# A change to a kernel

A Trainium2 kernel in raw Bass. Each change is traced through the code before it is run; then its result is given, and at the end why.

## The inputs

From the reference program:

~~~python
D_MODEL = 1024
BATCH = 1
SEQ = 512
DEPTH = 1
HEAD_DIM = 64
N_ATTN_HEADS = 8
ATTN_WIDTH = N_ATTN_HEADS * HEAD_DIM
N_CONV_GROUPS = 8
CONV_WIDTH = D_MODEL - ATTN_WIDTH
CONV_K = 3
IN_WIDTH = 3 * ATTN_WIDTH + 3 * CONV_WIDTH
DILATED_BRANCHES = ((128, 1), (512, 4), (2048, 16))
MAX_HALF = max(w // 2 for w, _ in DILATED_BRANCHES)
Q_BLOCK = 128
N_EXPERTS = 32
TOP_K = 4
D_FF = D_MODEL
SWIGLU_ALPHA = 1.702
SWIGLU_LIMIT = 7.0
EXPERT_BLOCK = 256
RMS_EPS = 1e-5
NEG_INF = -1e30
kernel_name = "hybrid_dilated_attn_shortconv_moe_encoder"
_drawn_inputs = setup_inputs
def setup_inputs(seed: int = 0) -> dict:
    key = jax.random.key(seed)
    ks = jax.random.split(key, 16)
    f32 = jnp.float32
    def gain(k, n):
        return jnp.ones((DEPTH, n), f32) + 0.02 * jax.random.normal(k, (DEPTH, n), f32)
    return {
        "x": jax.random.normal(ks[0], (BATCH, SEQ, D_MODEL), f32),
        "mix_norm_g": gain(ks[1], D_MODEL),
        "w_in": jax.random.normal(ks[2], (DEPTH, D_MODEL, IN_WIDTH), f32) * D_MODEL ** -0.5,
        "conv_w": jax.random.normal(ks[3], (DEPTH, CONV_K, CONV_WIDTH), f32) * CONV_K ** -0.5,
        "attn_out_norm_g": gain(ks[4], ATTN_WIDTH),
        "conv_out_norm_g": gain(ks[5], CONV_WIDTH),
        "w_out": jax.random.normal(ks[6], (DEPTH, D_MODEL, D_MODEL), f32) * D_MODEL ** -0.5,
        "ffn_norm_g": gain(ks[7], D_MODEL),
        "w_router": jax.random.normal(ks[8], (DEPTH, D_MODEL, N_EXPERTS), f32) * D_MODEL ** -0.5,
        "b_router": 0.01 * jax.random.normal(ks[9], (DEPTH, N_EXPERTS), f32),
        "w_gate_up": jax.random.normal(ks[10], (DEPTH, N_EXPERTS, D_MODEL, 2 * D_FF), f32) * D_MODEL ** -0.5,
        "b_gate_up": 0.01 * jax.random.normal(ks[11], (DEPTH, N_EXPERTS, 2 * D_FF), f32),
        "w_down": jax.random.normal(ks[12], (DEPTH, N_EXPERTS, D_FF, D_MODEL), f32) * D_FF ** -0.5,
        "b_down": 0.01 * jax.random.normal(ks[13], (DEPTH, N_EXPERTS, D_MODEL), f32),
        "final_norm_g": jnp.ones((D_MODEL,), f32) + 0.02 * jax.random.normal(ks[14], (D_MODEL,), f32),
    }
def setup_inputs(seed=0):
    import zlib
    import numpy as np
    out = dict(_drawn_inputs(seed))
    spreads = {}
    factors = {'b_gate_up': 8.0, 'b_down': 8.0, 'final_norm_g': 2.873}
    for name, (base, spread) in spreads.items():
        noise = np.random.default_rng([zlib.crc32(name.encode()), seed]).standard_normal(out[name].shape)
        drawn = base * np.exp(spread * noise) if base else spread * noise
        out[name] = __import__('jax').numpy.asarray(drawn.astype(out[name].dtype))
    for name, factor in factors.items():
        out[name] = (out[name] * factor).astype(out[name].dtype)
    return out
~~~

## The kernel

This version passes the check below. Parts that the changes do not touch are left out, as marked.

~~~python
from contextlib import ExitStack
import math
import concourse.bass as bass
from concourse import mybir
P = 128
F32 = mybir.dt.float32
F32R = mybir.dt.float32r
I32 = mybir.dt.int32
U32 = mybir.dt.uint32
ALU = mybir.AluOpType
ACT = mybir.ActivationFunctionType
AX = mybir.AxisListType
SEQ, D_MODEL = 512, 1024
TT = SEQ // P
KD = D_MODEL // P
HEADS, HEAD_DIM = 8, 64
# ... lines 17 to 21 left out
D_FF = D_MODEL
EPS = 1e-5
LIMIT, ALPHA = 7.0, 1.702
CHUNK = 2048
RAW_FRONT, SPLIT_FRONT = 4, 2
RAW = 12
GU_CHUNKS = D_MODEL // P
DN_CHUNKS = D_FF // (2 * P)
JOB = GU_CHUNKS + DN_CHUNKS
IN_FLIGHT = 3
BODY = 1
TURNS = BODY * JOB // RAW
FIRST = 2
TILE = 96
# ... lines 36 to 41 stand in the diff
NONE = 65535
MASKED = -1e30
def front_chunks():
# ... lines 45 to 53 left out
def build(nc, x, mix_norm_g, w_in, conv_w, attn_out_norm_g, conv_out_norm_g, w_out, ffn_norm_g,
          w_router, b_router, w_gate_up, b_gate_up, w_down, b_down, final_norm_g, out):
    chunks = front_chunks()
    N_IN = len(chunks)
    N_FRONT = N_IN + D_MODEL // (2 * P)
    tiles_of = [TT if c[0] == "v" else 2 for c in chunks]
    first_tile = [sum(tiles_of[:i]) for i in range(N_IN + 1)]
# ... lines 61 to 63 left out
    ctx = ExitStack()
    def sb(name, shape, dt=F32):
        return ctx.enter_context(nc.sbuf_tensor(name, shape, dt))
    def sem(name):
        return ctx.enter_context(nc.semaphore(name))
    def overlay(offset, *tensors):
        with ExitStack() as c:
            if offset:
                c.enter_context(nc.sbuf_tensor(f"before_{tensors[0][0]}", [P, offset // 4], F32))
            got = [c.enter_context(nc.sbuf_tensor(n, s, d)) for n, s, d in tensors]
        return got if len(got) > 1 else got[0]
    with ctx:
        raw01 = sb("raw01", [P, RAW_FRONT, CHUNK])
        with ExitStack() as front_only:
            hi01 = front_only.enter_context(nc.sbuf_tensor("hi01", [P, SPLIT_FRONT, CHUNK], F32R))
            lo01 = front_only.enter_context(nc.sbuf_tensor("lo01", [P, SPLIT_FRONT, CHUNK], F32R))
        raw_g = sb("raw_g", [P, 2 * SPLIT_FRONT, CHUNK])
# ... lines 81 to 100 left out
        w_r = sb("w_r", [P, KD, E])
        b_r = sb("b_r", [P, E])
        K, W = 1024, 896
        merged = overlay(0, ("merged", [P, KD, SEQ], F32))
        sq_x = overlay(0, ("sq_x", [P, D_MODEL], F32))
        xnT_hi, xnT_lo = overlay(16 * K, ("xnT_hi", [P, KD, SEQ], F32R), ("xnT_lo", [P, KD, SEQ], F32R))
        qk_hi, qk_lo = overlay(48 * K, ("qk_hi", [P, 2, 2, SEQ], F32R), ("qk_lo", [P, 2, 2, SEQ], F32R))
        v_sb = overlay(64 * K, ("v_sb", [P, TT, AW], F32))
        x_sb = overlay(64 * K, ("x_sb", [P, TT, D_MODEL], F32))
        probs, pT = overlay(80 * K, ("probs", [P, TT, SEQ], F32), ("pT", [P, 2, TT, SEQ], F32))
        diff, step4, step16, seen, seen_b, seen_c = overlay(
            80 * K, ("diff", [P, W], I32), ("step4", [P, W], I32), ("step16", [P, W], I32),
            ("seen", [P, W], F32), ("seen_b", [P, W], F32), ("seen_c", [P, W], F32))
        absd, log_m, bias_h, gb_sb, gc_sb, u_sb, z_sb, sq_sb, tap = overlay(
            104 * K, ("absd", [P, W], F32), ("log_m", [P, W], F32), ("bias_h", [P, 2, W], F32),
            ("gb_sb", [P, SEQ], F32), ("gc_sb", [P, SEQ], F32), ("u_sb", [P, 2, SEQ], F32),
            ("z_sb", [P, SEQ + 2], F32), ("sq_sb", [P, 2, SEQ], F32), ("tap", [P, SEQ], F32))
        mT_hi, mT_lo = overlay(16 * K, ("mT_hi", [P, KD, SEQ], F32R), ("mT_lo", [P, KD, SEQ], F32R))
        x1 = overlay(48 * K, ("x1", [P, TT, D_MODEL], F32))
        x1T = overlay(64 * K, ("x1T", [P, KD, SEQ], F32))
        xn = x1
        sq_x1 = overlay(126 * K, ("sq_x1", [P, D_MODEL], F32))
        pick_1, chosen_p = overlay(64 * K, ("pick_1", [P, TT, TILE], F32), ("chosen_p", [P, TT, TOPK, E], F32))
        pick, iota_n = overlay(28 * K, ("pick", [P, TT, TILE], F32), ("iota_n", [P, TILE], F32))
        empty = overlay(88 * K, ("empty", [P, ROWS // P * 4], U32))
        (logits, top_v, top_i, top_f, gexp, gsum, chosen, mask, rank, dest_f, dest, entry,
         iota_e, base_e, before, cnt_f, token, token_1) = overlay(
            92 * K, ("logits", [P, TT, E], F32), ("top_v", [P, TT, 8], F32), ("top_i", [P, TT, 8], U32),
# ... lines 129 to 133 left out
            ("token", [P, TT], F32), ("token_1", [P, TT], F32))
        raw_b = overlay(32 * K, ("raw_b", [P, 2, CHUNK], F32))
        raw_f = overlay(0, ("raw_f", [P, 2, CHUNK], F32))
# ... lines 137 to 148 stand in the diff
        params_loaded = sem("params_loaded")
        g_mix_loaded = sem("g_mix_loaded")
        front_loaded = [sem(f"front_loaded{i}") for i in range(RAW_FRONT)]
# ... lines 152 to 186 left out
        b_gu_loaded, b_dn_loaded = sem("b_gu_loaded"), sem("b_dn_loaded")
        b_gu_spread, b_dn_spread = sem("b_gu_spread"), sem("b_dn_spread")
        w_loaded = [sem(f"w_loaded{i}") for i in range(RAW)]
        w_used = sem("w_used")
        gather_list_loaded, x_gathered = sem("gather_list_loaded"), sem("x_gathered")
        x_got_cleared = sem("x_got_cleared")
# ... lines 193 to 199 stand in the diff
        sum_loaded = [sem(f"sum_loaded{t}") for t in range(TT)]
        ss_f_ready, var_f_ready, std_f_ready = sem("ss_f_ready"), sem("var_f_ready"), sem("std_f_ready")
        rstd_f_ready, out_ready, out_stored = sem("rstd_f_ready"), sem("out_ready"), sem("out_stored")
        def raw_slot(m):
            for ring in (raw01, raw_a, raw_d, raw_b, raw_e, raw_c):
                if m < ring.shape[1]:
                    return ring[:, m, :]
                m -= ring.shape[1]
        def gu_chunk(n, i):
            return i if n == 0 else n * JOB - DN_CHUNKS + i
        def dn_chunk(n, i):
            return n * JOB + 2 * GU_CHUNKS + i
        def last_dn_chunk(i):
            return FIRST * JOB - DN_CHUNKS + i
        def later(first, b, step):
            return first if isinstance(b, int) and b == 0 else b * step + first
        assert BODY * JOB == TURNS * RAW
        def expert(j):
            return j % E if isinstance(j, int) else j & (E - 1)
        def round_(j):
            return j // E if isinstance(j, int) else j >> (E.bit_length() - 1)
        def fixed(eng, value):
            return value if isinstance(value, int) else eng.snap(eng.to_reg(value))
        def job_no(eng, n, b):
            return fixed(eng, later(n, b, BODY))
        def turns_of(eng, b):
            return [fixed(eng, later(16 * (turn + 1), b, 16 * TURNS)) for turn in range(TURNS + 2)]
        def is_split(i):
            return next(c[0] for n, c in enumerate(chunks) if i < first_tile[n + 1]) == "qk"
        def conv_tile(c):
            return [t for i in range(N_IN) if chunks[i][0] == "conv" for t in range(first_tile[i], first_tile[i + 1])][c]
# ... lines 231 to 234 left out
        def first_half(ring, n):
            return ring[:, 0, :].rearrange("p (k two n) -> p k two n", k=KD, two=2)[:, :, n, :]
        def bodies(eng):
            eng.wait_ge(extra_ready, 1)
            extra = eng.value_load(extra_sb[0:1, 0:1], min_val=0, max_val=ROUNDS - 1)
            jobs = extra * E + (E - FIRST + BODY - 1)
            return eng.snap(jobs if BODY == 1 else (jobs * 171) >> 9)
        def wait_used(eng, s):
            if s < N_IN:
                eng.wait_ge(proj_ready, first_tile[s + 1])
            elif (s - N_IN) % 2 == 0:
                eng.wait_ge(mix_half_used, (s - N_IN) // 2 + 1)
            else:
                eng.wait_ge(mix_ready, 2 * TT * ((s - N_IN) // 2 + 1))
        block = ctx.enter_context(nc.Block())
        @block.sync
        def _(sp):
            for t in range(TT):
                sp.dma_start(x_sb[:, t, :], x[0, t * P:(t + 1) * P, :]).then_inc(x_loaded[t], 16)
            w_in_v = w_in[0].rearrange("(k p) n -> p k n", p=P)
            for s in range(N_FRONT):
                if s >= RAW_FRONT:
                    sp.wait_ge(front_hi, s - RAW_FRONT + 1)
                    sp.wait_ge(front_lo, s - RAW_FRONT + 1)
                slot = raw01[:, s % RAW_FRONT, :]
                for n in range(2):
                    if s < N_IN:
                        c = chunks[s][1 + n]
                        src = w_in_v[:, :, c * P:(c + 1) * P]
                        dst = slot.rearrange("p (k two n) -> p k two n", k=KD, two=2)[:, :, n, :]
                    else:
                        c = 2 * (s - N_IN) + n
                        src, dst = w_out[0, c * P:(c + 1) * P, :], slot[:, n * D_MODEL:(n + 1) * D_MODEL]
                    sp.dma_start(dst, src).then_inc(first_loaded[n] if s == 0 else front_loaded[s % RAW_FRONT], 16)
            def load_gu(e, i, m, b, turns):
                wait_slot(m, b, turns)
# ... lines 271 to 278 stand in the diff
                if m >= RAW:
                    sp.wait_ge(w_used, used)
                    return
                if m < RAW_FRONT:
                    s = N_IN + m
                    sp.wait_ge(front_hi, s + 1)
                    sp.wait_ge(front_lo, s + 1)
                elif m == RAW_FRONT:
                    sp.wait_ge(conv_ready, NC_)
                    sp.wait_ge(sq_attn_summed, NA)
                    sp.wait_ge(sq_conv_summed, NC_)
                    sp.wait_ge(scores_taken, HEADS * TT)
                elif m == RAW_FRONT + 2:
                    sp.wait_ge(lists_emptied, 16)
                elif m == RAW_FRONT + 3:
                    wait_used(sp, N_FRONT - 1)
                elif m == RAW_FRONT + 5:
                    sp.wait_ge(ss_1_ready, TT)
                elif m == RAW_FRONT + 6:
                    sp.wait_ge(router_ready, TT)
            def job(n, b=0):
                j, turns = job_no(sp, n, b), turns_of(sp, b)
                e, before_e = fixed(sp, expert(j)), fixed(sp, expert(j - 1))
                for i in range(GU_CHUNKS):
                    load_gu(e, i, gu_chunk(n, i), b, turns)
                for i in range(DN_CHUNKS):
                    load_dn(before_e, i, dn_chunk(n - 1, i), b, turns)
            for i in range(GU_CHUNKS):
                load_gu(0, i, i, 0, turns_of(sp, 0))
            job(1)
            count = bodies(sp)
            with sp.Fori(0, count) as b:
                for n in range(FIRST, FIRST + BODY):
                    job(n, b)
            turns = turns_of(sp, count)
            last_e = fixed(sp, expert(later(FIRST - 1, count, BODY)))
            for i in range(DN_CHUNKS):
                load_dn(last_e, i, last_dn_chunk(i), count, turns)
            sp.wait_ge(extra_ready, 1)
            sp.wait_ge(lists_ready, 16 * TT * TOPK)
            sp.dma_start(g_fin_row[:, :], final_norm_g.partition_broadcast(P)).then_inc(g_fin_loaded, 16)
            stored, used = (fixed(sp, later(FIRST * n, count, BODY * n)) for n in (16, JOB))
            sp.wait_ge(y_stored, stored)
            sp.wait_ge(w_used, used)
            for t in range(TT):
                sp.dma_start(raw01[:, t, 0:D_MODEL], sum_rows[t * P:(t + 1) * P, :]).then_inc(sum_loaded[t], 16)
            for t in range(TT):
                sp.wait_ge(out_ready, t + 1)
                sp.dma_start(out[0, t * P:(t + 1) * P, :], raw01[:, t, 0:D_MODEL]).then_inc(out_stored, 16)
            sp.wait_ge(out_stored, 16 * TT)
        @block.gpsimd
        def _(pool):
# ... lines 331 to 355 left out
            for m in range(2, len(BRANCHES) + 1):
                made(pool.tensor_scalar(seen_b[:, :], seen[:, :], float(m), math.log(m) * inv,
                                        ALU.is_equal, ALU.mult))
                made(pool.tensor_tensor(log_m[:, :], log_m[:, :], seen_b[:, :], ALU.add))
            def bias(h):
# ... lines 361 to 363 left out
                made(pool.tensor_scalar(bias_h[:, h % 2, :], absd[:, :], -slope * HEAD_DIM ** 0.5, None, ALU.mult))
                pool.tensor_tensor(bias_h[:, h % 2, :], bias_h[:, h % 2, :], log_m[:, :], ALU.add)\
                    .then_inc(bias_ready, 1)
            bias(0)
            per_p = [(g_merge[:, 0:NA], attn_out_norm_g[0].rearrange("(k p) -> p k", p=P)),
                     (g_merge[:, NA:KD], conv_out_norm_g[0].rearrange("(k p) -> p k", p=P)),
# ... lines 370 to 373 left out
                     (g_ffn_row[:, :], ffn_norm_g[0].partition_broadcast(P)),
                     (b_r[:, :], b_router[0].partition_broadcast(P)),
# ... lines 376 to 378 left out
            def convolve(c):
                dst = merged[:, NA + c, :]
                pool.wait_ge(proj_taken, conv_tile(CONV_DONE[c]) + 1)
                made(pool.tensor_tensor(z_sb[:, 1:SEQ + 1], gc_sb[:, :], u_sb[:, c % 2, :], ALU.mult))
                made(pool.tensor_scalar(dst, z_sb[:, 0:SEQ], conv_c[:, 0, c:c + 1], None, ALU.mult))
                for i in (1, 2):
                    made(pool.tensor_scalar(tap[:, :], z_sb[:, i:SEQ + i], conv_c[:, i, c:c + 1], None, ALU.mult))
                    made(pool.tensor_tensor(dst, dst, tap[:, :], ALU.add))
                pool.tensor_tensor(dst, dst, gb_sb[:, :], ALU.mult).then_inc(conv_ready, 1)
# ... lines 388 to 393 left out
            for c in range(1, NC_):
                convolve(c)
            pool.wait_ge(scores_ready, HEADS * TT)
# ... lines 397 to 402 stand in the diff
                      allow_small_or_imprecise_dtypes=True).then_inc(consts_made, 1)
            pool.iota(base_e[:, :], pattern=[[LIST, E]], base=0, channel_multiplier=0,
                      allow_small_or_imprecise_dtypes=True).then_inc(consts_made, 1)
# ... lines 406 to 417 left out
            for t in range(2, TT):
                pool.wait_ge(xn_scaled, t + 1)
                pool.tensor_tensor(xn[:, t, :], xn[:, t, :], g_ffn_row[:, :], ALU.mult).then_inc(xn_pool_ready, 1)
            last_token = pool.to_reg(SEQ - 1)
            def list_row(j):
                return fixed(pool, expert(j) * LIST + round_(j) * TILE)
            def load_list(dst, row, done):
                pool.dma_start(dst[0:TILE, :], lists[bass.ds(row, TILE), :]).then_inc(done, 16)
            def gather(j):
                row, lists_, turned = list_row(j), fixed(pool, j * 16 - 16), fixed(pool, j * 2)
                pool.wait_ge(x_gathered, j * 16 - 16)
                load_list(gather_list, row, gather_list_loaded)
                pool.wait_ge(xn_stored, 16 * TT)
                pool.wait_ge(gather_list_loaded, lists_)
                pool.wait_ge(got_turned, turned)
                gather_rows()
            def gather_rows():
                pool.indirect_dma_start(out=x_got[0:TILE, :], out_offset=None, in_=xn_rows,
                                        in_offset=bass.IndirectOffsetOnAxis(ap=gather_list[0:TILE, 0:1], axis=0),
                                        bounds_check=last_token, oob_is_err=False).then_inc(x_gathered, 16)
            def scatter(j, after):
                pool.wait_ge(y_ready, fixed(pool, j + 1))
                then = after()
                pool.wait_ge(x1_stored, 16 * TT)
                pool.wait_ge(lists_ready, 16 * TT * TOPK)
                pool.indirect_dma_start(out=sum_rows, in_=y_out[0:TILE, :], in_offset=None,
                                        out_offset=bass.IndirectOffsetOnAxis(ap=scatter_list[0:TILE, 0:1], axis=0),
# ... lines 445 to 454 stand in the diff
                load_list(scatter_list, row, scatter_list_loaded)
            pool.wait_ge(x_got_cleared, 1)
            pool.wait_ge(xn_stored, 16 * TT)
# ... lines 458 to 461 left out
            pool.wait_ge(entry_made, 1)
            pool.wait_ge(entry_ready, 1)
            for n in range(TT * TOPK):
# ... lines 465 to 472 stand in the diff
                gather(j + 1)
                if n > 1:
# ... lines 475 to 486 stand in the diff
            with pool.Fori(0, count) as b:
                for n in range(FIRST, FIRST + BODY):
                    job(n, b)
            end = fixed(pool, later(FIRST, count, BODY))
            dn_loads = fixed(pool, later(FIRST * 16, count, BODY * 16))
            row = scatter(end - 2, lambda: list_row(end - 1))
            pool.wait_ge(b_dn_loaded, dn_loads)
            load_scatter_list(end - 1, row)
            spread_dn()
            stored = scatter(end - 1, lambda: fixed(pool, end * 16))
# ... lines 497 to 499 left out
        def _(act):
# ... lines 501 to 512 left out
            def split_front(s):
                act.wait_ge(front_loaded[s % RAW_FRONT], front_loads(s))
                if s >= SPLIT_FRONT:
                    wait_used(act, s - SPLIT_FRONT)
                act.activation(hi01[:, s % SPLIT_FRONT, :], raw01[:, s % RAW_FRONT, :], ACT.Copy)\
                   .then_inc(front_hi, 1)
# ... lines 519 to 524 left out
            for k in range(KD):
# ... lines 526 to 536 left out
            for s in range(3):
                for n in range(tiles_of[s]):
                    take(s, n)
                if s < 2:
                    split_front(s + 2)
# ... lines 542 to 553 left out
            for h in range(HEADS):
# ... lines 555 to 557 left out
                split_front(s + 1)
                act.wait_ge(max_ready, h + 1)
                for t in range(TT):
                    act.activation(probs[:, t, :], probs[:, t, :], ACT.Exp, bias=neg_max[:, h * TT + t:h * TT + t + 1],
                                   scale=HEAD_DIM ** -0.5, accum_out=den[:, h * TT + t:h * TT + t + 1])\
# ... lines 563 to 570 left out
                    square_conv((h - 5) // 2)
            take(N_IN - 2, 1)
            take_pair(NA - 1)
# ... lines 574 to 587 stand in the diff
            def split_merged(k):
                if k >= NA:
                    act.wait_ge(conv_ready, k - NA + 1)
                act.activation(mT_hi[:, k, :], merged[:, k, :], ACT.Copy, scale=g_merge[:, k:k + 1])\
# ... lines 592 to 595 left out
            split_front(N_IN + 1)
            square_conv(3)
            for k in range(NA, KD):
                split_merged(k)
# ... lines 600 to 609 stand in the diff
                if t:
                    act.wait_ge(ss_1_ready, t)
                act.activation(sq_x1[:, :], x1[:, t, :], ACT.Square, accum_out=ss_1[:, t:t + 1])\
# ... lines 613 to 631 left out
            for t in range(TT):
                act.activation(xn[:, t, :], x1[:, t, :], ACT.Copy, scale=rstd_1[:, t:t + 1]).then_inc(xn_scaled, 1)
# ... lines 634 to 641 left out
            def turned(j, dst, bank_ready, ready):
                for g in range(2):
                    act.wait_ge(bank_ready, j * 2 + (g + 1))
                    act.activation(dst[:, g * TT:(g + 1) * TT, :].rearrange("p k n -> p (k n)"), bank[6 + g][:, 0:TT * TILE],
                                   ACT.Copy).then_inc(ready, 1)
            def sigmoid(j):
# ... lines 648 to 654 stand in the diff
                act.activation(y_out[0:TILE, :], y_out[0:TILE, :], ACT.Copy,
                               scale=scatter_list[0:TILE, 1:2].bitcast(F32)).then_inc(y_ready, 1)
            turned(0, xT, got_turned, xT_ready)
            sigmoid(0)
            def job(n, b=0):
                j = job_no(act, n, b)
                load_bias_gu(j)
# ... lines 662 to 668 stand in the diff
            job(1)
            count = bodies(act)
            with act.Fori(0, count) as b:
                for n in range(FIRST, FIRST + BODY):
                    job(n, b)
# ... lines 674 to 680 stand in the diff
                act.wait_ge(sum_loaded[t], 16)
                if t:
                    act.wait_ge(ss_f_ready, t)
                act.activation(y_out[:, :], raw01[:, t, 0:D_MODEL], ACT.Square, accum_out=ss_f[:, t:t + 1])\
# ... lines 685 to 688 left out
        def _(dve):
# ... lines 690 to 701 left out
            dve.scalar_tensor_tensor(absd[:, :], absd[:, :], -1.0, absd[:, :], ALU.mult, ALU.max)\
               .then_inc(bits_ready, 1)
            for t in range(TT):
                dve.wait_ge(ss_x_ready, t + 1)
                dve.tensor_scalar(std_x[:, t:t + 1], ss_x[:, t:t + 1], 1.0 / D_MODEL, EPS, ALU.mult, ALU.add)\
# ... lines 707 to 710 left out
                dve.tensor_scalar(x_sb[:, t, :], x_sb[:, t, :], rstd_x[:, t:t + 1], None, ALU.mult)\
                   .then_inc(x_scaled, 1)
            def split_front(s):
                dve.wait_ge(front_hi, s + 1)
                dve.wait_ge(front_loaded[s % RAW_FRONT], front_loads(s))
                if s >= SPLIT_FRONT:
                    wait_used(dve, s - SPLIT_FRONT)
                dve.tensor_tensor(lo01[:, s % SPLIT_FRONT, :], raw01[:, s % RAW_FRONT, :],
                                  hi01[:, s % SPLIT_FRONT, :], ALU.subtract).then_inc(front_lo, 1)
# ... lines 720 to 726 left out
            for k in range(KD):
                dve.wait_ge(xnT_hi_ready, k + 1)
                dve.scalar_tensor_tensor(xnT_lo[:, k, :], bank[k][:, :], g_mix[:, k:k + 1], xnT_hi[:, k, :],
                                         ALU.mult, ALU.subtract).then_inc(xnT_lo_ready, 1)
# ... lines 731 to 756 left out
            for h in range(HEADS):
# ... lines 758 to 768 left out
                cols = slice(h * TT, (h + 1) * TT)
# ... lines 770 to 776 left out
                for t in range(TT):
                    dve.tensor_scalar(probs[:, t, :], probs[:, t, :], rden[:, h * TT + t:h * TT + t + 1], None,
                                      ALU.mult).then_inc(probs_ready, 1)
# ... lines 780 to 789 left out
            def split_merged(k):
                dve.wait_ge(mT_hi_ready, k + 1)
                dve.scalar_tensor_tensor(mT_lo[:, k, :], merged[:, k, :], g_merge[:, k:k + 1], mT_hi[:, k, :],
                                         ALU.mult, ALU.subtract).then_inc(mT_lo_ready, 1)
# ... lines 794 to 800 left out
            dve.tensor_reduce(ss_g, bank[7][:, 0:TT * KD].rearrange("p (t g k) -> p t g k", t=TT, g=2),
                                  AX.X, ALU.add).then_inc(sums_taken, 1)
            dve.wait_ge(sums_taken, 1)
            dve.tensor_scalar(std_g, ss_g, 1.0 / AW, EPS, ALU.mult, ALU.add).then_inc(var_g_ready, 1)
# ... lines 805 to 808 left out
            for t in range(TT):
                for n in range(2):
                    dve.wait_ge(mix_ready, 2 * t + n + 1)
                    dst = x1[:, t, n * 512:(n + 1) * 512]
                    dve.scalar_tensor_tensor(dst, bank[2 * t + n][:, :], rstd_g[:, 2 * t:2 * t + 1], dst,
                                             ALU.mult, ALU.add).then_inc(mix_taken, 1)
# ... lines 815 to 818 left out
            def add_conv(t):
                for n in range(2):
# ... lines 821 to 823 left out
                    dve.scalar_tensor_tensor(dst, bank[2 * t + n][:, :], rstd_g[:, 2 * t + 1:2 * t + 2], dst,
                                             ALU.mult, ALU.add).then_inc(mix_taken, 1)
# ... lines 826 to 838 left out
            dve.tensor_scalar(std_1, ss_1, 1.0 / D_MODEL, EPS, ALU.mult, ALU.add).then_inc(var_1_ready, 1)
# ... lines 840 to 856 left out
            def gain_xn(t):
                dve.wait_ge(xn_scaled, t + 1)
                dve.tensor_tensor(xn[:, t, :], xn[:, t, :], g_ffn_row[:, :], ALU.mult).then_inc(xn_dve_ready, 1)
# ... lines 860 to 863 left out
            did(dve.tensor_tensor(rank[:, :, :], bank[1][:, 0:TT * E].rearrange("p (t e) -> p t e", t=TT),
                                  base_e[:, :].unsqueeze(1).to_broadcast([P, TT, E]), ALU.add))
            dve.wait_ge(iota_n_made, 1)
            for t in range(TT):
                dve.tensor_scalar(pick[:, t, :], iota_n[:, :], rank[:, t, 0:1], mask[:, t, 0:1],
                                  ALU.is_equal, ALU.mult).then_inc(pick_ready, 1)
            gain_xn(1)
            dve.tensor_tensor(token_1[:, :], token[:, :], mask[:, :, 1], ALU.mult).then_inc(pick_1_ready, 1)
            for t in range(TT):
                dve.tensor_scalar(pick_1[:, t, :], iota_n[:, :], float(LIST), rank[:, t, 1:2],
                                  ALU.add, ALU.is_equal).then_inc(pick_1_ready, 1)
            for t in range(TT):
                did(dve.tensor_tensor(chosen_p[:, t, :, :], chosen[:, t, :, :],
                                      rank[:, t, :].unsqueeze(1).to_broadcast([P, TOPK, E]), ALU.mult))
            dve.wait_ge(places_1_ready, 1)
            dve.tensor_scalar(gather_list[0:TILE, 0:1], bank[4][0:TILE, 0:1], float(NONE), None, ALU.add)\
               .then_inc(list_1_ready, 1)
            did(dve.tensor_reduce(dest_f[:, :], chosen_p[:, :, :, :].rearrange("p t k e -> p (t k) e"), AX.X, ALU.add))
            did(dve.tensor_copy(dest[:, :], dest_f[:, :]))
            dve.wait_ge(gate_exp_ready, 1)
            did(dve.tensor_reduce(gsum[:, 0, :], gexp[:, :, :], AX.X, ALU.add))
            did(dve.reciprocal(gsum[:, 1, :], gsum[:, 0, :]))
            dve.wait_ge(entry_made, 1)
            for t in range(TT):
                ins = dve.tensor_scalar(entry[:, t * TOPK:(t + 1) * TOPK, 1].bitcast(F32), gexp[:, t, :],
                                        gsum[:, 1, t:t + 1], None, ALU.mult)
            ins.then_inc(entry_ready, 1)
            dve.wait_ge(counts_ready, 1)
            did(dve.tensor_reduce(cnt_f[:, 0:1], bank[5][:, 0:E], AX.X, ALU.max))
            did(dve.tensor_scalar(cnt_f[:, 1:2], cnt_f[:, 0:1], float(TILE), None, ALU.is_gt))
            for r in range(2, ROUNDS):
# ... lines 895 to 956 stand in the diff
                dve.wait_ge(ss_f_ready, t + 1)
                dve.tensor_scalar(std_f[:, t:t + 1], ss_f[:, t:t + 1], 1.0 / D_MODEL, EPS, ALU.mult, ALU.add)\
                   .then_inc(var_f_ready, 1)
# ... lines 960 to 962 left out
                row = raw01[:, t, 0:D_MODEL]
                dve.scalar_tensor_tensor(row, row, rstd_f[:, t:t + 1], g_fin_row[:, :], ALU.mult, ALU.mult)\
                   .then_inc(out_ready, 1)
        @block.tensor
        def _(pe):
# ... lines 968 to 971 left out
            for t in range(TT):
# ... lines 973 to 975 left out
                for k in range(KD):
# ... lines 977 to 979 left out
            def project(s, n, first=0, last=KD):
# ... lines 981 to 987 left out
                hi = hi01[:, s % 2, :].rearrange("p (k n) -> p k n", k=KD)
                lo = lo01[:, s % 2, :].rearrange("p (k n) -> p k n", k=KD)
                for k in range(first, last):
                    if i == 0:
                        pe.wait_ge(xnT_lo_ready, k + 1)
                    if chunks[s][0] == "v":
                        cols = slice(n * P, (n + 1) * P)
                        ins = product(bank[i % 2][:, 0:2 * P], xnT_hi[:, k, cols], xnT_lo[:, k, cols],
                                      hi[:, k, :], lo[:, k, :], k == 0, k == KD - 1)
                    else:
                        cols = slice(n * P, (n + 1) * P)
# ... lines 999 to 1073 left out
            for half in range(2):
                if half == 0:
                    pe.wait_ge(proj_taken, first_tile[N_IN])
                    pe.wait_ge(pair_taken, NA)
                for c in range(2):
# ... lines 1079 to 1083 left out
                    for t in range(TT):
                        for n in range(2):
# ... lines 1086 to 1094 left out
                            for i in range(2):
                                k, q, cols = 4 * half + 2 * c + i, slice(t * P, (t + 1) * P), \
# ... lines 1097 to 1111 left out
            for t in range(TT):
                pe.wait_ge(mask_ready, t + 1)
                ins = pe.matmul(bank[1][:, t * E:(t + 1) * E], before[:, :], mask[:, t, :], start=t == 0, stop=t == TT - 1)
                if t < TT - 1:
                    pe.matmul(bank[1][:, (t + 1) * E:TT * E], ones[:, :],
                              mask[:, t, :].unsqueeze(1).to_broadcast([P, TT - 1 - t, E]), start=False, stop=False)
# ... lines 1118 to 1123 left out
            for t in range(TT):
# ... lines 1125 to 1129 left out
                for k in range(KD):
# ... lines 1131 to 1141 left out
            def transpose_got(j):
                pe.wait_ge(x_gathered, j * 16)
                turn(x_got, got_turned)
            def turn(src, done):
                for g in range(2):
                    for k in range(TT):
                        ins = pe.transpose(bank[6 + g][:, k * TILE:(k + 1) * TILE],
# ... lines 1149 to 1167 stand in the diff
                w = raw_slot(m % RAW)
                for h in range(2):
                    k = 2 * i + h
                    first, last = k == 0, k == KD - 1
                    for r in range(GROUPS):
                        bank_, cols = bank[4 + r // 2], slice(r % 2 * QUARTER, (r % 2 + 1) * QUARTER)
                        at = h * D_MODEL + r * QUARTER
                        for c in range(GROUPS):
                            pe.matmul(bank_[c * GROUP:(c + 1) * GROUP, cols], aT[:, k, c * GROUP:(c + 1) * GROUP],
                                      w[:, at:at + QUARTER], start=first and r % 2 == 0, stop=last and r > 0)
                        at = h * D_MODEL + GROUPS * QUARTER
                        ins = pe.matmul(bank_[TILE:P, cols], aT[:, k, r * GROUP:(r + 1) * GROUP],
                                        w[:, at:at + QUARTER], start=first and r % 2 == 0, stop=last and r > 0)
                ins.then_inc(w_used, 1)
# ... lines 1182 to 1185 left out
            def job(n, b=0):
                j, turns = job_no(pe, n, b), turns_of(pe, b)
                pe.wait_ge(gu_taken, j)
                pe.wait_ge(xT_ready, j * 2 + 2)
# ... lines 1190 to 1198 stand in the diff
                for i in range(DN_CHUNKS):
                    m = dn_chunk(n - 1, i)
                    down(m, i, turns[m // RAW])
            job(1)
            count = bodies(pe)
            with pe.Fori(0, count) as b:
# ... lines 1205 to 1213 stand in the diff
_INS = ['x', 'mix_norm_g', 'w_in', 'conv_w', 'attn_out_norm_g', 'conv_out_norm_g', 'w_out', 'ffn_norm_g',
        'w_router', 'b_router', 'w_gate_up', 'b_gate_up', 'w_down', 'b_down', 'final_norm_g']
_OUTS = [((1, SEQ, D_MODEL), 'float32')]
# ... lines 1217 to 1233 left out
~~~

## The check

Each version is built for the chip and then run in the instruction-level simulator with its race detector on. The run must end, and the outputs must be finite and agree with the reference within bounds. A version can fail by a data race, a semaphore race, a deadlock, NaN or inf, wrong values, a read of memory that it has not written, or a refusal by the build. The simulator fills memory that was never written with NaN and refuses most reads of bytes that still belong to an earlier tile.

## Change 1, to the kernel above

~~~diff
--- before.py
+++ after.py
@@ -36,6 +36,7 @@
 GROUP = 32
 GROUPS = TILE // GROUP
 QUARTER = D_MODEL // 4
+COLS = P // GROUP
 ROUNDS = -(-SEQ // TILE)
 LIST = (ROUNDS + 1) * TILE
 ROWS = E * LIST
@@ -137,12 +138,16 @@
         xT, aT, x_got = overlay(16 * K, ("xT", [P, KD, TILE], F32), ("aT", [P, KD, TILE], F32),
                                 ("x_got", [P, D_MODEL], F32))
         gate_in, lin_in, sig_in = overlay(
-            48 * K, ("gate_in", [P, D_FF], F32), ("lin_in", [P, D_FF], F32), ("sig_in", [P, D_FF], F32))
+            48 * K, ("gate_in", [P, GROUPS, QUARTER], F32), ("lin_in", [P, GROUPS, QUARTER], F32),
+            ("sig_in", [P, GROUPS, QUARTER], F32))
         y_out, raw_c, raw_d = overlay(64 * K, ("y_out", [P, D_MODEL], F32), ("raw_c", [P, 2, CHUNK], F32),
                                       ("raw_d", [P, 1, CHUNK], F32))
-        b_bc, raw_a, raw_e = overlay(98 * K, ("b_bc", [P, 3 * D_FF], F32), ("raw_a", [P, 2, CHUNK], F32),
+        b_dn, b_row, b_gu, raw_a, raw_e = overlay(98 * K, ("b_dn", [P, 2 * D_FF], F32), ("b_row", [P, 2, QUARTER], F32),
+                                     ("b_gu", [P, 2, QUARTER], F32), ("raw_a", [P, 2, CHUNK], F32),
                                      ("raw_e", [P, 1, CHUNK], F32))
         g_fin_row = overlay(92 * K, ("g_fin_row", [P, D_MODEL], F32))
+        with ExitStack() as expert_banks:
+            gu_bank = expert_banks.enter_context(nc.psum_tensor("gu_bank", [P, GROUPS, 512], F32))
         bank = [ctx.enter_context(nc.psum_tensor(f"bank{i}", [P, 512], F32)) for i in range(8)]
         x_loaded = [sem(f"x_loaded{t}") for t in range(TT)]
         x_again = sem("x_again")
@@ -193,7 +198,7 @@
         got_turned, xT_ready = sem("got_turned"), sem("xT_ready")
         gu_taken, gate_clamped, lin_clamped = sem("gu_taken"), sem("gate_clamped"), sem("lin_clamped")
         sig_ready, lin_gated, act_ready = sem("sig_ready"), sem("lin_gated"), sem("act_ready")
-        act_turned, aT_ready = sem("act_turned"), sem("aT_ready")
+        aT_ready, b_row_cleared = sem("aT_ready"), sem("b_row_cleared")
         y_taken, y_ready = sem("y_taken"), sem("y_ready")
         scatter_list_loaded, y_stored = sem("scatter_list_loaded"), sem("y_stored")
         g_fin_loaded = sem("g_fin_loaded")
@@ -271,8 +276,8 @@
                 sp.dma_start(raw_slot(m % RAW), w_gate_up[0, e, i * P:(i + 1) * P, :]).then_inc(w_loaded[m % RAW], 16)
             def load_dn(e, i, m, b, turns):
                 wait_slot(m, b, turns)
-                sp.dma_start(raw_slot(m % RAW).rearrange("p (i n) -> p i n", i=2),
-                             w_down[0, e, 2 * i * P:2 * (i + 1) * P, :].rearrange("(i p) n -> p i n", p=P))\
+                sp.dma_start(raw_slot(m % RAW),
+                             w_down[0, e].rearrange("(p i h) n -> i p (h n)", p=P, i=DN_CHUNKS)[i])\
                   .then_inc(w_loaded[m % RAW], 16)
             def wait_slot(m, b, turns):
                 used = fixed(sp, later(m - (RAW - 1), b, BODY * JOB)) if m >= RAW else 0
@@ -397,6 +402,7 @@
             for t in range(TT):
                 pool.dma_start(x1[:, t, :], x[0, t * P:(t + 1) * P, :]).then_inc(x_again, 16)
             pool.wait_ge(pair_ready, NA)
+            pool.memset(b_row[:, :, :], 0.0).then_inc(b_row_cleared, 1)
             made(pool.memset(empty[:, :], NONE))
             pool.dma_start(lists.rearrange("(p r) c -> p (r c)", p=P), empty[:, :]).then_inc(lists_emptied, 16)
             pool.iota(iota_e[:, :], pattern=[[1, E]], base=0, channel_multiplier=0,
@@ -445,10 +451,8 @@
                                         bounds_check=last_token, oob_is_err=False,
                                         compute_op=ALU.add).then_inc(y_stored, 16)
                 return then
-            def spread_gu():
-                pool.partition_broadcast(b_bc[:, 0:2 * D_FF], b_bc[0:1, 0:2 * D_FF]).then_inc(b_gu_spread, 1)
             def spread_dn():
-                pool.partition_broadcast(b_bc[:, 2 * D_FF:3 * D_FF], b_bc[0:1, 2 * D_FF:3 * D_FF]).then_inc(b_dn_spread, 1)
+                pool.partition_broadcast(b_dn[:, 0:D_FF], b_dn[0:1, 0:D_FF]).then_inc(b_dn_spread, 1)
             def load_scatter_list(j, row):
                 if not (isinstance(j, int) and j == 0):
                     pool.wait_ge(y_stored, j * 16)
@@ -465,8 +469,6 @@
                 pool.indirect_dma_start(out=lists, out_offset=bass.IndirectOffsetOnAxis(ap=dest[:, n:n + 1], axis=0),
                                         in_=entry[:, n, :], in_offset=None, bounds_check=last_place,
                                         oob_is_err=False).then_inc(lists_ready, 16)
-            pool.wait_ge(b_gu_loaded, 16)
-            spread_gu()
             pool.wait_ge(lists_ready, 16 * TT * TOPK)
             def job(n, b=0):
                 j = job_no(pool, n, b)
@@ -475,12 +477,9 @@
                     dn_loads = scatter(j - 2, lambda: fixed(pool, j * 16))
                 else:
                     dn_loads = j * 16
-                gu_loads = fixed(pool, j * 16 + 16)
                 pool.wait_ge(b_dn_loaded, dn_loads)
-                pool.wait_ge(b_gu_loaded, gu_loads)
                 row = list_row(j - 1)
                 spread_dn()
-                spread_gu()
                 load_scatter_list(j - 1, row)
             job(1)
             count = bodies(pool)
@@ -574,14 +573,17 @@
             split_front(N_IN)
             square_conv(2)
             def load_bias_gu(j):
-                if not (isinstance(j, int) and j == 0):
-                    act.wait_ge(gu_taken, j)
-                act.dma_start(b_bc[0:1, 0:2 * D_FF], b_gate_up[0, bass.ds(fixed(act, expert(j)), 1), :])\
+                if isinstance(j, int) and j == 0:
+                    act.wait_ge(b_row_cleared, 1)
+                else:
+                    act.wait_ge(b_gu_spread, j)
+                row = b_gate_up[0, bass.ds(fixed(act, expert(j)), 1), :]
+                act.dma_start(b_row[0:P:GROUP, :, :], row.rearrange("o (two q n) -> (o q) two n", two=2, q=COLS))\
                    .then_inc(b_gu_loaded, 16)
             def load_bias_dn(j):
                 if not (isinstance(j, int) and j == 0):
                     act.wait_ge(y_taken, j)
-                act.dma_start(b_bc[0:1, 2 * D_FF:3 * D_FF], b_down[0, bass.ds(fixed(act, expert(j)), 1), :])\
+                act.dma_start(b_dn[0:1, 0:D_FF], b_down[0, bass.ds(fixed(act, expert(j)), 1), :])\
                    .then_inc(b_dn_loaded, 16)
             wait_used(act, N_IN - 1)
             act.wait_ge(params_loaded, 16 * 9)
@@ -600,10 +602,10 @@
             act.wait_ge(var_g_ready, 1)
             act.activation(std_g, std_g, ACT.Sqrt).then_inc(std_g_ready, 1)
             act.wait_ge(probs_turned, HEADS * TT)
+            split_front(N_IN + 2)
+            split_front(N_IN + 3)
             load_bias_gu(0)
             load_bias_dn(0)
-            split_front(N_IN + 2)
-            split_front(N_IN + 3)
             def square_x1(t):
                 act.wait_ge(mix_taken, TT * 2 + 2 * t + 2)
                 act.dma_start(sum_rows[t * P:(t + 1) * P, :], x1[:, t, :]).then_inc(x1_stored, 16)
@@ -648,7 +650,7 @@
                 act.wait_ge(gate_clamped, j + 1)
                 if not (isinstance(j, int) and j == 0):
                     act.wait_ge(act_ready, j)
-                act.activation(sig_in[0:TILE, :], gate_in[0:TILE, :], ACT.Sigmoid, scale=ALPHA).then_inc(sig_ready, 1)
+                act.activation(sig_in[:, :, :], gate_in[:, :, :], ACT.Sigmoid, scale=ALPHA).then_inc(sig_ready, 1)
             def scale_y(j):
                 act.wait_ge(scatter_list_loaded, j * 16 + 16)
                 act.wait_ge(y_taken, j + 1)
@@ -662,7 +664,6 @@
                 if n > 1:
                     scale_y(j - 2)
                     load_bias_dn(j - 1)
-                turned(j - 1, aT, act_turned, aT_ready)
                 turned(j + 1, xT, got_turned, xT_ready)
                 sigmoid(j)
             turned(1, xT, got_turned, xT_ready)
@@ -674,7 +675,6 @@
             end = fixed(act, later(FIRST, count, BODY))
             scale_y(end - 2)
             load_bias_dn(end - 1)
-            turned(end - 1, aT, act_turned, aT_ready)
             scale_y(end - 1)
             act.activation(std_f[:, 0:1], ss_1[:, 0:1], ACT.Sqrt)
             for t in range(TT):
@@ -895,62 +895,72 @@
                 did(dve.scalar_tensor_tensor(cnt_f[:, 1:2], cnt_f[:, 0:1], float(r * TILE), cnt_f[:, 1:2],
                                              ALU.is_gt, ALU.add))
             dve.tensor_copy(extra_sb[:, :], cnt_f[:, 1:2]).then_inc(extra_ready, 1)
+            def spread_gu():
+                dve.stream_shuffle(b_gu[:, :, :], b_row[:, :, :], [0] * GROUP).then_inc(b_gu_spread, 1)
             def clamp(j, used):
                 dve.wait_ge(b_gu_spread, j + 1)
                 dve.wait_ge(w_used, used)
                 if isinstance(j, int) and j == 0:
                     dve.wait_ge(xn_stored, 16 * TT)
                 else:
-                    dve.wait_ge(act_turned, j * 2)
-                for n in range(2):
-                    cols = slice(n * 512, (n + 1) * 512)
-                    dve.tensor_tensor(gate_in[0:TILE, cols], bank[n][0:TILE, :], b_bc[0:TILE, cols], ALU.add)
-                dve.tensor_tensor(lin_in[0:TILE, 0:512], bank[2][0:TILE, :], b_bc[0:TILE, D_FF:D_FF + 512], ALU.add)
-                for g in range(GROUPS):
-                    ins = dve.tensor_tensor(lin_in[g * GROUP:(g + 1) * GROUP, 512:1024], bank[g][TILE:P, :],
-                                            b_bc[TILE:P, D_FF + 512:2 * D_FF], ALU.add)
-                ins.then_inc(gu_taken, 1)
+                    dve.wait_ge(aT_ready, j)
+                gate_b, lin_b = (b_gu[:, n, :].unsqueeze(1).to_broadcast([P, GROUPS, QUARTER]) for n in range(2))
+                dve.tensor_tensor(gate_in[:, :, :], gu_bank[:, :, 0:QUARTER], gate_b, ALU.add)
+                dve.tensor_tensor(lin_in[:, :, :], gu_bank[:, :, QUARTER:2 * QUARTER], lin_b, ALU.add)\
+                   .then_inc(gu_taken, 1)
                 dve.wait_ge(gu_taken, j + 1)
-                dve.tensor_scalar(gate_in[0:TILE, :], gate_in[0:TILE, :], LIMIT, None, ALU.min).then_inc(gate_clamped, 1)
-                dve.tensor_scalar(lin_in[0:TILE, :], lin_in[0:TILE, :], LIMIT, -LIMIT, ALU.min, ALU.max)\
+                dve.tensor_scalar(gate_in[:, :, :], gate_in[:, :, :], LIMIT, None, ALU.min).then_inc(gate_clamped, 1)
+                dve.tensor_scalar(lin_in[:, :, :], lin_in[:, :, :], LIMIT, -LIMIT, ALU.min, ALU.max)\
                    .then_inc(lin_clamped, 1)
             def gate(j):
                 dve.wait_ge(gate_clamped, j + 1)
                 dve.wait_ge(lin_clamped, j + 1)
-                dve.scalar_tensor_tensor(lin_in[0:TILE, :], lin_in[0:TILE, :], 1.0, gate_in[0:TILE, :],
+                dve.scalar_tensor_tensor(lin_in[:, :, :], lin_in[:, :, :], 1.0, gate_in[:, :, :],
                                          ALU.add, ALU.mult)\
                    .then_inc(lin_gated, 1)
                 dve.wait_ge(lin_gated, j + 1)
                 dve.wait_ge(sig_ready, j + 1)
-                dve.tensor_tensor(lin_in[0:TILE, :], lin_in[0:TILE, :], sig_in[0:TILE, :], ALU.mult).then_inc(act_ready, 1)
+                dve.tensor_tensor(lin_in[:, :, :], lin_in[:, :, :], sig_in[:, :, :], ALU.mult).then_inc(act_ready, 1)
+            def turn_act(j, used):
+                dve.wait_ge(act_ready, j + 1)
+                if not (isinstance(j, int) and j == 0):
+                    dve.wait_ge(w_used, used)
+                dve.transpose(aT[:, :, :].rearrange("p k (r t) -> p k r t", r=GROUPS),
+                              lin_in[:, :, :].rearrange("p r (f k) -> p k r f", k=KD)).then_inc(aT_ready, 1)
             def take_y(j, used):
                 dve.wait_ge(b_dn_spread, j + 1)
                 dve.wait_ge(w_used, used)
                 if not (isinstance(j, int) and j == 0):
                     dve.wait_ge(y_stored, j * 16)
                 places = [(bank[4], 0), (bank[4], QUARTER), (bank[5], 0)]
-                dve.tensor_tensor(y_out[0:TILE, 0:512], bank[4][0:TILE, :], b_bc[0:TILE, 2 * D_FF:2 * D_FF + 512], ALU.add)
+                dve.tensor_tensor(y_out[0:TILE, 0:512], bank[4][0:TILE, :], b_dn[0:TILE, 0:512], ALU.add)
                 dve.tensor_tensor(y_out[0:TILE, 512:768], bank[5][0:TILE, 0:QUARTER],
-                                  b_bc[0:TILE, 2 * D_FF + 512:2 * D_FF + 768], ALU.add)
+                                  b_dn[0:TILE, 512:768], ALU.add)
                 for g, (bank_, col) in enumerate(places):
                     ins = dve.tensor_tensor(y_out[g * GROUP:(g + 1) * GROUP, 768:1024], bank_[TILE:P, col:col + QUARTER],
-                                            b_bc[TILE:P, 2 * D_FF + 768:3 * D_FF], ALU.add)
+                                            b_dn[TILE:P, 768:1024], ALU.add)
                 ins.then_inc(y_taken, 1)
+            dve.wait_ge(b_gu_loaded, 16)
+            spread_gu()
             clamp(0, GU_CHUNKS)
             gate(0)
+            turn_act(0, 0)
             def job(n, b=0):
                 j = job_no(dve, n, b)
-                if n > 1:
-                    take_y(j - 2, later(dn_chunk(n - 2, DN_CHUNKS - 1) + 1, b, BODY * JOB))
+                gu_loads = fixed(dve, j * 16 + 16)
+                dve.wait_ge(b_gu_loaded, gu_loads)
+                done = fixed(dve, later(dn_chunk(n - 1, DN_CHUNKS - 1) + 1, b, BODY * JOB))
+                spread_gu()
                 clamp(j, later(gu_chunk(n, GU_CHUNKS - 1) + 1, b, BODY * JOB))
                 gate(j)
+                turn_act(j, done)
+                take_y(j - 1, done)
             job(1)
             count = bodies(dve)
             with dve.Fori(0, count) as b:
                 for n in range(FIRST, FIRST + BODY):
                     job(n, b)
             end = fixed(dve, later(FIRST, count, BODY))
-            take_y(end - 2, later(FIRST * JOB - DN_CHUNKS, count, BODY * JOB))
             take_y(end - 1, later(FIRST * JOB, count, BODY * JOB))
             dve.wait_ge(g_fin_loaded, 16)
             for t in range(TT):
@@ -1149,19 +1159,15 @@
                                            src[0:TILE, (g * TT + k) * P:(g * TT + k + 1) * P],
                                            ident[0:TILE, 0:TILE])
                     ins.then_inc(done, 1)
-            def turn_act(j):
-                pe.wait_ge(act_ready, j + 1)
-                turn(lin_in, act_turned)
             def gate_up(m, i, loads):
                 pe.wait_ge(w_loaded[m % RAW], loads)
                 w = raw_slot(m % RAW)
                 first, last = i == 0, i == GU_CHUNKS - 1
+                w = w.rearrange("p (two q n) -> p q two n", two=2, q=COLS)
                 for r in range(GROUPS):
-                    for c in range(GROUPS):
-                        pe.matmul(bank[r][c * GROUP:(c + 1) * GROUP, :], xT[:, i, c * GROUP:(c + 1) * GROUP],
-                                  w[:, r * 512:(r + 1) * 512], start=first, stop=last)
-                    ins = pe.matmul(bank[r][TILE:P, :], xT[:, i, r * GROUP:(r + 1) * GROUP], w[:, 1536:2048],
-                                    start=first, stop=last)
+                    for c in range(COLS):
+                        ins = pe.matmul(gu_bank[c * GROUP:(c + 1) * GROUP, r, :], xT[:, i, r * GROUP:(r + 1) * GROUP],
+                                        w[:, c], start=first, stop=last)
                 ins.then_inc(w_used, 1)
             def down(m, i, loads):
                 pe.wait_ge(w_loaded[m % RAW], loads)
@@ -1190,9 +1196,7 @@
                 for i in range(GU_CHUNKS):
                     m = gu_chunk(n, i)
                     gate_up(m, i, turns[m // RAW])
-                    if i == 3:
-                        turn_act(j - 1)
-                pe.wait_ge(aT_ready, j * 2)
+                pe.wait_ge(aT_ready, j)
                 transpose_got(j + 1)
                 if n > 1:
                     pe.wait_ge(y_taken, j - 1)
@@ -1205,9 +1209,8 @@
                 for n in range(FIRST, FIRST + BODY):
                     job(n, b)
             end, turns = fixed(pe, later(FIRST, count, BODY)), turns_of(pe, count)
-            turn_act(end - 1)
             pe.wait_ge(y_taken, end - 1)
-            pe.wait_ge(aT_ready, end * 2)
+            pe.wait_ge(aT_ready, end)
             for i in range(DN_CHUNKS):
                 m = last_dn_chunk(i)
                 down(m, i, turns[m // RAW])
~~~

### Trace

1. Hunks in order.
 - `COLS = P // GROUP` = 4.
 - Overlays: `gate_in`, `lin_in`, `sig_in` become [P,3,256]; `b_bc` splits into `b_dn`, `b_row`, `b_gu`; `gu_bank` [P,3,512] is added in PSUM.
 - Semaphores: `act_turned` goes, `b_row_cleared` comes.
 - `load_dn`: a new row order of `w_down`.
 - Pool: a memset of `b_row`; `spread_gu` and its waits go; `spread_dn` uses `b_dn`.
 - ACT: new `load_bias_gu` and `load_bias_dn`; two `split_front` calls move ahead of the bias loads; sigmoid covers 128 partitions; the `turned(..., aT, ...)` calls go.
 - DVE: `spread_gu` by `stream_shuffle`, new `clamp` and `gate`, new `turn_act` by `transpose`, and `take_y(j - 1)` at the end of a job.
 - PE: `turn_act` goes, `gate_up` gets a new layout, `aT_ready` counts 1 per job.

2. Space. `b_dn` is 8192 B, `b_row` 2048, `b_gu` 2048: 12288 in all, exactly the old `b_bc`. `raw_a` therefore stays at 110K. The three activation buffers shrink from 12K to 9K, inside 48K to 57K. `xT`, `aT`, `x_got` keep their places. `gu_bank` is 6144 B per partition and its stack closes before `bank0` is allocated, so it lies over banks 0 to 2, with each `r` in one 2 KiB bank.

3. Who owned the new bias bytes? `b_row` is 106K to 108K, over `absd` (104K to 107.5K) and `log_m` (107.5K to 111K). Both are read by Pool in `bias(h)`. The memset comes after `pool.wait_ge(scores_ready, HEADS * TT)` and `pair_ready, NA`, which follow the use of every bias. `b_gu` (108K to 110K) is first written by DVE after `b_gu_loaded`, itself after `b_row_cleared`. `load_bias_dn(0)` now writes 98K to 102K, over `pT` (88K to 104K). ACT has run `take_pair(NA - 1)` and waited for `probs_turned, HEADS * TT`; the body of `take_pair` is left out, but the old `load_bias_gu(0)` wrote these same bytes of partition 0 at nearly this point, and the new place is later. No new overlap appears.

4. Can the new wait in `load_bias_gu(0)` block for ever? It needs Pool's memset, which comes after the waits for `scores_ready` and `pair_ready`. ACT has passed the pairs and, through `split_merged`, Pool's convolutions. The moved `split_front(N_IN + 2)` and `(N_IN + 3)` wait for front loads and for `mix_half_used` or `mix_ready`, which PE raises without any expert bias. That closes.

5. Bias values. The source row of 2048 becomes [4,2,256] under `"o (two q n) -> (o q) two n"`; `o` has size 1, so the merge is well defined in value. Partition 32c receives gate quarter c and linear quarter c. The memset has filled the other rows, so `stream_shuffle` reads nothing unwritten, and mask `[0] * GROUP` copies partition 32c over its own quadrant. A DMA may step 32 partitions in dim 0. Reuse of `b_row`: load j waits for `b_gu_spread, j`, that is, shuffles 0 to j-1. DVE waits for `16j + 16` before shuffle j, and `clamp(j)` waits for `b_gu_spread, j + 1`. `b_gu` is overwritten only after `clamp(j-1)` waited for `gu_taken, j`.

6. `gate_up`. `w[:, c]` is [128,2,256], 512 columns. Output is `gu_bank[32c:32c+32, r, :]`, one bank, one quadrant. Twelve matmuls cover 3 banks × 4 quadrants, and each pair has one accumulation group. The Trainium skill's PSUM page says a `first_mm` clears a bank over the quadrants written, so neighbouring groups keep their bits. All 128 partitions are written before `clamp` reads them. The 3-D rhs with a 2-D out has a shape precedent in the mask broadcast matmul, and its strides are legal element steps. DVE reads three banks in one instruction, which the Trainium skill's advanced-details page allows on trn2; there is only one PSUM input.

7. PSUM order. `clamp(j)` waits for `w_used` = 8 at j=0 and 16 at j=1, the end of that job's gate chunks. PE's next job waits for `gu_taken, j` before writing, so DVE and PE do not meet in banks 0 to 2. In the expert jobs banks 6 and 7 now serve only `transpose_got`; PE's `xT_ready, j * 2 + 2` shows ACT has drained job j's copy before `transpose_got(j + 1)`.

8. Does the transpose agree with the new weights? Input view is [p,k,r,f] with feature offset `f * 8 + k`; output view is [p,k,r,t]. Each 32×32 block in quadrant c gives `aT[32c+f, k, 32r+t]` = token 32r+t, feature `256c + 8f + k` = 8p + k. `load_dn` chunk i holds row `p*8 + i*2 + h` at column `h * 1024 + n`; `down` uses `k = 2 * i + h`. Row 8p + k on both sides. `h` and `n` are adjacent in DRAM, so the merge is contiguous. The Vector page gives the 32×32 block behaviour; the Trainium skill does not settle whether this builder takes the 4-D fp32 form, a residual doubt.

9. Hazards around `aT` and `lin_in`. `turn_act(j)` waits for `act_ready, j + 1` (the multiply on the same engine needs it) and for `done`. For n=1, `done` = 12·0+19+1 = 20, after down(0) used chunks 16 to 19. For n=2 with b=0 it is 32; b=1 gives 44. So PE has finished reading the old `aT`. PE's `aT_ready, j` covers transposes 0 to j-1. `clamp(j)` waits for `aT_ready, j` before overwriting `lin_in`; `sig_in` is protected by `act_ready, j`, and `gate_in` by the prior `sig_ready`. `aT` at first write has PE's mixing behind it through `w_used`.

10. Does moving `take_y` make a cycle? Job 1: DVE clamps 1, sigmoid 1 comes from ACT job 1, down(0) needs `aT_ready` 1, already given. Then `take_y(0)` needs `b_dn_spread` 1 from Pool job 1. Job 2: PE down(1) needs `y_taken` 1, given. ACT `scale_y(0)` needs `y_taken` 1, then loads bias 1 and reaches sigmoid 2. Pool scatters job 0, giving `y_stored` 16, and spreads bias 1; DVE `take_y(1)` needs exactly `y_stored` 16 and `b_dn_spread` 2. A middle job j repeats this with j-1 and `(j - 1) * 16`. No engine waits for its own later work.

11. Bias reuse and tail. `load_bias_dn(j - 1)` waits for `y_taken, j - 1`, so `b_dn` is free before its load and spread. At the end the last DVE job has taken end-2; the remaining `take_y(end - 1, ...)` waits for 24 + 12·count, the last chunk 23 + 12·count plus one. PE waits for `y_taken, end - 1` and `aT_ready, end`, both supplied. Each DVE job j now ends with `take_y(j - 1)`, so the removed tail call is not missed.

12. Operands and leftovers. The old `act_turned` has no remaining waiter in the diff. The full-width ops start at partition 0, and `take_y` keeps one SBUF input per instruction, so no quadrant mismatch of two SBUF inputs arises.

13. Forecast. No fault follows from the printed lines. The riskiest new access is the DVE write of `aT` while an earlier down may still read it; `dve.wait_ge(w_used, used)` with `used = done` closes it. The remaining risk is the builder's acceptance of the 4-D transpose and of the `(o q)` merge. The version should pass.

Verdict before the run: it passes the check (chance of passing: 82 in 100).

### Result

The version passed the check. It also gave the right result on a Trainium2 chip.

## Why change 1 passed

A near version deadlocked:

~~~text
DeadlockException: Deadlock detected!
simulate(): machine quiescent with 6 timeline(s) still parked — deadlock:
  The program has branches, so an instruction said to be still to come may never run.
  Core 0: DVE is stuck at I-1816 (EventSemaphore, just before kernel.py:936): b_gu_loaded (Sem187) is 512 and must be >= 528. Everything found on this core that adds to it has run; ACT I-1059 (DMACopy, kernel.py:581) is the last in program order.
  Core 0: ACT is stuck at I-1118 (Activation, kernel.py:657): y_taken (Sem217) is 30 and must be >= 31. DVE I-1826 (TensorTensor, kernel.py:940) adds 1 on each pass of its loop, and DVE is stuck in that loop at I-1816; 1 more instruction would add to it.
[cut]
~~~

From that version to this one:

~~~diff
--- before.py
+++ after.py
@@ -946,16 +946,14 @@
             gate(0)
             turn_act(0, 0)
-            dve.wait_ge(b_gu_loaded, 32)
-            spread_gu()
             def job(n, b=0):
                 j = job_no(dve, n, b)
+                gu_loads = fixed(dve, j * 16 + 16)
+                dve.wait_ge(b_gu_loaded, gu_loads)
+                done = fixed(dve, later(dn_chunk(n - 1, DN_CHUNKS - 1) + 1, b, BODY * JOB))
+                spread_gu()
                 clamp(j, later(gu_chunk(n, GU_CHUNKS - 1) + 1, b, BODY * JOB))
                 gate(j)
-                done = fixed(dve, later(dn_chunk(n - 1, DN_CHUNKS - 1) + 1, b, BODY * JOB))
-                gu_loads = fixed(dve, j * 16 + 32)
                 turn_act(j, done)
-                dve.wait_ge(b_gu_loaded, gu_loads)
                 take_y(j - 1, done)
-                spread_gu()
             job(1)
             count = bodies(dve)
~~~

The easiest place to break was the wait for the gate/up bias on the last trip. ACT issues `load_bias_gu(j)` once per job, for j from 0 to end − 1, so `b_gu_loaded` ends at 16·end. The passing DVE job waits at its start for `gu_loads = fixed(dve, j * 16 + 16)`, which load j supplies, and only then shuffles; the last job waits for exactly 16·end.

The near version waited for `j * 16 + 32`, the load of the following job, before `take_y(j - 1, done)`. Middle trips can proceed, because ACT starts job j + 1 with that load. The last job has no following load. The message fits j = 31: DVE needs 528 = 16·33, while 512 = 16·32 is all that ACT supplies ("Everything found on this core that adds to it has run"). ACT waits for `y_taken` 31, which matches `scale_y(end - 2)` with end = 32, and that is `take_y(30)`, parked behind the DVE wait. With BODY = 1 and no extra rounds, count is 30 and end is 32.

The rule comes from the code's counts, confirmed by the message: a wait may not ask for more increments than the producer issues over the whole run.

The trace in hindsight. The forecast was right. Steps 5 and 10 decided it: load j meets wait `16j + 16`, and the order of jobs 1, 2 and a middle j has no cycle. The gap is that neither step sets the last job's `b_gu_loaded` wait against ACT's total of 16·end; step 11 does the tail only for `b_dn`, `y_taken`, `w_used` and `aT_ready`. That total is where the near version failed. Step 3 rested partly on the left-out body of `take_pair`. The result settles the doubts of steps 8 and 13: the build accepted the 4-D transpose and the `(o q)` merge, and the chip gave right values.

To carry over. When a loop's wait for a loaded operand is moved one job ahead, compare the wait's value on the last trip with the total the loading engine issues, since the middle trips can all pass.
